# A change to a kernel

A Trainium2 kernel in Tile. Each change is traced through the code before it is run; then its result is given, and at the end why.

## The inputs

From the reference program:

~~~python
D_MODEL = 2048
BATCH = 1
SEQ = 256
DEPTH = 1
HEAD_DIM = 128
ATTN_Q_HEADS = 16
ATTN_KV_HEADS = 4
ATTN_GROUP = ATTN_Q_HEADS // ATTN_KV_HEADS
IDX_HEADS = 16
IDX_DIM = 64
TOPK_MAX = 256
Q_BLOCK = 128
RET_HEADS = 8
RET_QK_DIM = 128
RET_V_DIM = 256
RET_CHUNK = 128
ROPE_BASE = 10000.0
D_FF = 4 * D_MODEL
EPS = 1e-6
ATTN_W = ATTN_Q_HEADS * HEAD_DIM
KV_W = ATTN_KV_HEADS * HEAD_DIM
IDX_Q_W = IDX_HEADS * IDX_DIM
RET_QK_W = RET_HEADS * RET_QK_DIM
RET_V_W = RET_HEADS * RET_V_DIM
IN_SPLITS = (ATTN_W, KV_W, KV_W, IDX_Q_W, IDX_DIM, IDX_HEADS,
             RET_QK_W, RET_QK_W, RET_V_W, RET_V_W, D_MODEL, D_MODEL)
D_IN = ATTN_W + 2 * KV_W + IDX_Q_W + IDX_DIM + IDX_HEADS + 2 * RET_QK_W + 2 * RET_V_W + 2 * D_MODEL
kernel_name = "hybrid_dsa_retention_gated_block"
_drawn_inputs = setup_inputs
def setup_inputs(seed: int = 0) -> dict:
    key = jax.random.key(seed)
    ks = jax.random.split(key, 14)
    def w(k, shape, fan_in):
        return jax.random.normal(k, shape, jnp.float32) * fan_in ** -0.5
    def gain(k, shape):
        return 1.0 + 0.02 * jax.random.normal(k, shape, jnp.float32)
    return {
        "x": jax.random.normal(ks[0], (BATCH, SEQ, D_MODEL), jnp.float32),
        "ln1_g": gain(ks[1], (DEPTH, D_MODEL)),
        "w_in": w(ks[2], (DEPTH, D_MODEL, D_IN), D_MODEL),
        "q_norm_g": gain(ks[3], (DEPTH, HEAD_DIM)),
        "k_norm_g": gain(ks[4], (DEPTH, HEAD_DIM)),
        "ret_gn_g": gain(ks[5], (DEPTH, RET_V_W)),
        "ret_gn_b": 0.02 * jax.random.normal(ks[6], (DEPTH, RET_V_W), jnp.float32),
        "w_up_attn": w(ks[7], (DEPTH, ATTN_W, D_MODEL), ATTN_W),
        "w_up_ret": w(ks[8], (DEPTH, RET_V_W, D_MODEL), RET_V_W),
        "w_out": w(ks[9], (DEPTH, D_MODEL, D_MODEL), D_MODEL),
        "ln2_g": gain(ks[10], (DEPTH, D_MODEL)),
        "w_ff1": w(ks[11], (DEPTH, D_MODEL, D_FF), D_MODEL),
        "w_ff2": w(ks[12], (DEPTH, D_FF, D_MODEL), D_FF),
    }
def setup_inputs(seed=0):
    import zlib
    import numpy as np
    out = dict(_drawn_inputs(seed))
    spreads = {}
    factors = {'ln1_g': 2.672,
     'q_norm_g': 8.0,
     'k_norm_g': 8.0,
     'ret_gn_g': 8.0,
     'ret_gn_b': 8.0,
     'ln2_g': 9.87}
    for name, (base, spread) in spreads.items():
        noise = np.random.default_rng([zlib.crc32(name.encode()), seed]).standard_normal(out[name].shape)
        drawn = base * np.exp(spread * noise) if base else spread * noise
        out[name] = __import__('jax').numpy.asarray(drawn.astype(out[name].dtype))
    for name, factor in factors.items():
        out[name] = (out[name] * factor).astype(out[name].dtype)
    return out
~~~

## The kernel

This version passes the check below. Parts that the changes do not touch are left out, as marked.

~~~python
import math
from contextlib import ExitStack
import numpy as np
import concourse.bass as bass
import concourse.tile as tile
from concourse import mybir
from concourse._compat import with_exitstack
F32 = mybir.dt.float32
F32R = mybir.dt.float32r
I32 = mybir.dt.int32
AF = mybir.ActivationFunctionType
ALU = mybir.AluOpType
AX = mybir.AxisListType
P = 128
D = 2048
S = 256
T = S // P
DK = D // P
BN = 512
HD = 128
NKV = 4
GRP = 4
IH = 16
ID = 64
RH = 8
RD = 128
RV = 256
DFF = 4 * D
KC, HC = 4, 2
FG = 8
NG = DFF // (FG * P)
TOPK = min(256, S // 4)
EPS = 1e-6
BIG = 1e30
GONE = -3e38
OFF_AQ, OFF_AK, OFF_AV, OFF_IQ = 0, 2048, 2560, 3072
OFF_RQ, OFF_RK, OFF_RV, OFF_RG, OFF_GA, OFF_GB = 4176, 5200, 6224, 8272, 10320, 12368
IN = 368
IW = 3 * IN
C_ID = 0
C_CM = 128
C_DEC = 256
C_END = 2304
def constants():
    f = np.float32
    c = np.zeros((P, C_END), f)
    c[:, C_ID:C_ID + P] = np.eye(P, dtype=f)
    i = np.arange(P)
    c[:, C_CM:C_CM + P] = np.where(i[None, :] <= i[:, None], f(-BIG), f(-2 * BIG))
    lg = np.log(1.0 - np.exp2(-5.0 - np.arange(RH))).astype(f)
    diff = (i[None, :] - i[:, None]).astype(f)
    for h in range(RH):
        own, far = (np.exp((lg[h] * d).astype(np.float64)).astype(f) for d in (np.maximum(diff, 0), diff + f(P)))
        d = C_DEC + 2 * h * P
        c[:, d:d + P], c[:, d + P:d + 2 * P] = np.where(diff >= 0, own, f(0)), far
    inv = (10000.0 ** (-np.arange(0, RD, 2, dtype=np.float64) / RD)).astype(f)
    ang = (np.arange(S, dtype=f)[:, None] * inv[None, :]).astype(f).astype(np.float64)
    cos, sin = np.cos(ang).astype(f), np.sin(ang).astype(f)
    tab = np.zeros((P, 2, T, 2, RD), f)
    for k, sc in enumerate((f(1), f(RD ** -0.5))):
        for t in range(T):
            cs, sn = cos[t * P:(t + 1) * P] * sc, sin[t * P:(t + 1) * P] * sc
            tab[:, k, t, 0] = np.concatenate([cs, cs], 1)
            tab[:, k, t, 1] = np.concatenate([-sn, sn], 1)
    return c, tab.reshape(P, -1)
def stream():
    b = []
    def cols(key, off, n):
        b.extend(((key, i), "w_in", 0, DK, off + i * BN, BN) for i in range(n))
# ... lines 70 to 92 left out
HK = DK // 2
QUARTERS = {"A": (0, 0), "B": (0, 1), "C": (HK, 1), "D": (HK, 0)}
X11, X12, X22, G5, G6, G3, G7, X21 = 0, 1, 2, 3, 4, 5, 6, 6
PRODUCTS = ((X11, "A"), (G5, "A"), (G7, "B"), (G3, "C"), (G6, "C"), (X12, "D"), (X22, "D"))
ORDER = (0, 1, 3, 2, 4, 5, 6)
SUMS = {3: ("A", "B", 0), 6: ("A", "B", 1), 9: ("B", "C", 0), 12: ("B", "C", 1),
        15: ("C", "A", 0), 18: ("C", "A", 1), 22: ("D", "C", 0), 25: ("D", "C", 1)}
F2_HALVES = (1, 0)
def merged(g):
    f = iter([("F2", g - 1, i, h, s) for i in range(D // BN) for h in F2_HALVES for s in range(KC // HC)])
    out = []
    for n, p in enumerate(ORDER):
        for h in range(HK // KC):
            out += [("Q", g, n, h, s) for s in range(KC // HC)]
            if g > 1 or (n, h) > (0, 0):
                out.append(next(f))
        if p == 4:
            out.append(next(f))
    return out + list(f)
PAIR = (("UR", 0), ("UR", 1))
PARTS = ((0, 1, 2), (3,))
BESIDE = {"GA": "UA", "GB": "RG"}
def beside(key, u):
    f = iter([((BESIDE[key], 2 * u + i), h, s) for i in (1, 0) for h in range(DK // KC) for s in range(KC // HC)])
    begin = (key, u) == ("GA", 0)
    out = [next(f) for _ in range(4 if begin else 0)]
    for n, p in enumerate(ORDER):
        for h in range(HK // KC):
            out += [("Q", (key, u), n, h, s) for s in range(KC // HC)]
            if not begin or 2 * n + h not in (0, 10, 13):
                out.append(next(f))
        if p == 4:
            out.append(next(f))
    return out + list(f)
@with_exitstack
def block_kernel(ctx, tc, cst, rot, xt, gains, w, x, ret_gn_g, ret_gn_b, out):
    nc = tc.nc
    x, out = x[0], out[0]
    cp = ctx.enter_context(tc.tile_pool(name="cp", bufs=1))
    wp = ctx.enter_context(tc.tile_pool(name="wp", bufs=1))
    rp = ctx.enter_context(tc.tile_pool(name="rp", bufs=1, side="right"))
    sp = ctx.enter_context(tc.tile_pool(name="sp", bufs=1, side="right"))
    px = ctx.enter_context(tc.tile_pool(name="px", bufs=1, side="right"))
    ap = [ctx.enter_context(tc.tile_pool(name="a0", bufs=1)), tc.alloc_tile_pool(name="a1", bufs=1, reuse_waits="tile")]
    ep = tc.alloc_tile_pool(name="ep", bufs=1, side="right", reuse_waits="tile")
    dp = ctx.enter_context(tc.tile_pool(name="dp", bufs=1, space=bass.MemoryType.DRAM))
    PS = {}
    def banks(**n):
        for pool in reversed(list(PS.values())):
            pool.release()
        PS.clear()
        for name, bufs in n.items():
            PS[name] = tc.alloc_tile_pool(name=name + str(len(uid)), bufs=bufs, space=bass.MemoryType.PSUM, reuse_waits="tile")
        uid.append(0)
    uid = [0]
    ONE = dict(pm=4, pt=2, pa=2)
    TWO = dict(pf=4, pq=3, pt=1)
    THREE = dict(pt=1, pq=3, pf=4)
    banks(**ONE)
    W_NORM, W_SOFT, W_GN = 3, 5, 7
    n_stg, n_mid, n_sm = 8, {"ep": 12, "e4": 20}, 24
    late = {"ep": ep, "stg": ep}
    n_stage = [0]
    def nm(s):
        uid[0] += 1
        return f"{s}_{uid[0]}"
    def stage(shape=(P, BN)):
        n_stage[0] += 1
        pool, bufs = (late["stg"], 2) if n_stage[0] % 4 == 0 and "stg" in late else (sp, n_stg - 2)
        return pool.tile(list(shape), F32, tag="stg", name=nm("stg"), bufs=bufs)
    def mid(shape, dtype=F32):
        return late["ep"].tile(list(shape), dtype, tag="mid", name=nm("mid"), bufs=n_mid[late["ep"].name])
    def small(w):
        return sp.tile([P, w], F32, tag="small", name=nm("small"), bufs=n_sm)
    def psum_t():
        return PS["pt"].tile([P, BN], F32, tag="pt", name=nm("pt"))
    def psum_a():
        return PS["pa"].tile([P, BN], F32, tag="pa", name=nm("pa"))
    def act_pair(slot):
        a = ap[slot].tile([P, DK, 2, S], F32R, tag="act", name=nm("act"))
        return a[:, :, 0, :], a[:, :, 1, :], a
    work = []
    def step():
        for g in list(work):
            if next(g, work) is work:
                work.remove(g)
    def drain():
        while work:
            step()
    gT = cp.tile([P, 2 * DK + 2], F32, name="gT")
    nc.scalar.dma_start(gT, gains)
    g1, g2 = gT[:, 0:DK], gT[:, DK:2 * DK]
    gq, gk = gT[:, 2 * DK:2 * DK + 1], gT[:, 2 * DK + 1:2 * DK + 2]
    xts = px.tile([P, DK, S], F32, tag="big2", name="xts")
    nc.scalar.dma_start(xts[:, :1, :], xt[:, :1, :])
    xsb = [stage() for _ in range(T * 4)]
    csb = cp.tile([P, C_DEC], F32, name="csb")
    ident = csb[:, C_ID:C_ID + P]
    cmk = csb[:, C_CM:C_CM + P]
    warm = cp.tile([P, P], F32, name="warm")
    nc.vector.memset(warm, 0.0)
    wps = psum_a()
    for _ in range(11):
        nc.tensor.matmul(wps[:, :P], warm, warm, start=True, stop=True)
    wout = small(8)
    nc.scalar.activation(wout, warm[:, :8], AF.Copy)
    nc.vector.memset(warm, 1.0)
    at, B, use, off = {}, {}, [], 0
    for key, name, _, nk, _, n in stream():
        B[key] = (nk, n)
        for h in range(nk // KC):
            at[key, h] = (w[off:off + KC * P * n].rearrange("(p c n) -> p c n", p=P, c=KC), n)
            if name != "w_ff2" and key[0] not in QUARTERS and key[0] not in BESIDE.values() and key not in PAIR:
                use += [(z, h, s) for s in range(KC // HC) for z in {("AK", 0): (), ("I", 0): (("AK", 0), key)}.get(key, (key,))]
            off += KC * P * n
        if key == ("RG", 3):
            use += [z for gate in BESIDE for u in range(2) for z in beside(gate, u)]
# ... lines 210 to 214 left out
    def tile_of(item):
        if item[0] == "Q":
            return (PRODUCTS[ORDER[item[2]]][1], item[1], item[3]), 0
        if item[0] == "F2":
            return item[:4], 0
        return item[0], item[1]
    def sum_of(item):
        if item[0] == "Q":
            one = SUMS.get(4 * item[2] + 2 * item[3] + item[4])
            if one:
                return [((x, item[1], one[2]), 0) for x in one[:2]]
        return []
# ... lines 227 to 239 left out
    def ring(key):
        return key[0][0] in BESIDE.values() or (key[0][0] == "F2" and key[0][1] < NG - 1)
    LOAD_AHEAD, SPLIT_AHEAD = 8, 2
    HT = KC // HC
    XROWS = (3, 5, 6, 7)
    def load(i):
# ... lines 246 to 250 left out
        else:
            pool, tag, bufs = rp, "raw", 4
            if key[0][0] in QUARTERS:
                phase = type(key[0][1])
                quarter[phase] = quarter.get(phase, 0) + 1
                if (quarter[phase] - 1) % 6 >= 4:
                    pool, tag, bufs = late["f2"], "rawb", 2
            r = raws[key] = pool.tile([P, KC, BN], F32, tag=tag, name=nm("raw"), bufs=bufs)
        if i >= 2 * DK // KC:
            nc.sync.dma_start(r[:, :, :n], src)
        elif i % 2:
            (one, n0), k = at[loads[i - 1]], i // 2 * KC
            pieces = ((0, 1), (1, 1), (2, 2)) if i == 1 else ((0, 2), (2, 2))
            for c0, c in pieces:
                if k + c0:
# ... lines 266 to 273 left out
    def split(i):
        item = use[i]
        key, h = tile_of(item), item[-1]
        raw, n = raws[key], at[key][1]
        if sum_of(item):
            one, two = (raws[z] for z in sum_of(item))
            nc.vector.tensor_tensor(one, one, two, op=ALU.add)
        pool, bufs = wp, 3
        if i % 4 == 3 and "f1" in late and (late["f1_to"] is None or i < late["f1_to"]):
            pool, bufs = late["f1"], 1
            fourth.add(i)
        hi = pool.tile([P, HC, BN], F32R, tag="whi", name=nm("whi"), bufs=bufs)
        lo = pool.tile([P, HC, BN], F32R, tag="wlo", name=nm("wlo"), bufs=bufs)
        for c0, nk in ((0, 1), (1, 1)) if i < 4 else ((0, HC),):
            src = raw[:, h * HC + c0:h * HC + c0 + nk, :n]
            a, b = hi[:, c0:c0 + nk, :n], lo[:, c0:c0 + nk, :n]
            nc.scalar.activation(a, src, AF.Copy)
            nc.vector.tensor_tensor(b, src, a.bitcast(F32), op=ALU.subtract)
        parts[i] = (hi, lo)
    def room(i):
        return not ring(loads[i]) or second_w[0] - n_second[0] // HT < 2
    def depth(i):
        j = i + (3 - i) % 4
        return SPLIT_AHEAD + (j in fourth or (j == i + 3 and "f1" in late and (late["f1_to"] is None or j < late["f1_to"])))
    def ahead(i):
        for _ in range(2):
            while next_load[0] < len(loads) and first_use[next_load[0]] <= i + LOAD_AHEAD and room(next_load[0]):
                load(next_load[0])
                next_load[0] += 1
            while next_split[0] < min(len(use), i + depth(i) + 1):
                n_second[0] += ring(tile_of(use[next_split[0]]))
                split(next_split[0])
                next_split[0] += 1
    def weights(what):
        i = now[0]
        assert use[i] == what, (use[i], what)
        now[0] += 1
        ahead(i)
        return parts.pop(i)
    def run_block(key, act, before=None, ps=None, k0=0, k1=None):
        nk, n = B[key]
        ps = ps or [PS["pm"].tile([P, BN], F32, tag="pm", name=nm("pm")) for _ in range(T)]
        for k in range(k0, k1 or nk):
            if k % HC == 0:
                ws = weights((key, k // KC, k % KC // HC))
            if before:
                before(k)
            step()
            products(ps, [p[:, :n] for p in (ws[0][:, k % HC], ws[1][:, k % HC])], [act(k, t) for t in range(T)], k == 0, k == nk - 1)
        return [p[:, :n] for p in ps]
    def products(ps, ws, xs, first, last, skip=False):
        hi, lo = ws
        for p, (h, l) in zip(ps, xs):
            d = p[:, :hi.shape[-1]]
            nc.tensor.matmul(d, h, hi, start=first, stop=False, skip_group_check=skip)
            nc.tensor.matmul(d, h, lo, start=False, stop=False, skip_group_check=skip)
            nc.tensor.matmul(d, l, hi, start=False, stop=last, skip_group_check=skip)
    def of(a):
        return lambda k, t: tuple(z[:, k, t * P:(t + 1) * P] for z in a[:2])
    def rsqrt(v, n, mul):
        a, y, u = small(n), small(n), small(n)
        nc.vector.tensor_scalar(a, v, mul, EPS, op0=ALU.mult, op1=ALU.add)
        nc.vector.tensor_scalar(y.bitcast(I32), a.bitcast(I32), -0.5, float(0x5F3759DF), op0=ALU.mult, op1=ALU.add)
        for _ in range(3):
            nc.vector.tensor_tensor(u, y, y, op=ALU.mult)
            nc.vector.scalar_tensor_tensor(u, u, -0.5, a, op0=ALU.mult, op1=ALU.mult)
            nc.vector.scalar_tensor_tensor(y, u, 1.5, y, op0=ALU.add, op1=ALU.mult)
        return y
    def split_into(act, k0, nk, t, ps):
        src = ps.rearrange("p (c i) -> p c i", c=nk)
        hi = act[0][:, k0:k0 + nk, t * P:(t + 1) * P]
        lo = act[1][:, k0:k0 + nk, t * P:(t + 1) * P]
        nc.scalar.activation(hi, src, AF.Copy)
        nc.vector.tensor_tensor(lo, src, hi.bitcast(F32), op=ALU.subtract)
    def transpose_in(act, k0, t, src, wait=2):
        for _ in range(wait):
            yield
        ps = psum_t()
        for c in range(4):
            nc.tensor.transpose(ps[:, c * P:(c + 1) * P], src[:, c * P:(c + 1) * P], ident)
        split_into(act, k0, 4, t, ps)
    hT = act_pair(0)
    ss1 = small(T * 4)
    def prepare(k):
        for c in range(k + 2 if k else 0, min(k + 3, DK)):
            g, src = g1[:, c:c + 1], xts[:, c, :]
            nc.scalar.activation(hT[0][:, c, :], src, AF.Copy, scale=g)
            nc.vector.scalar_tensor_tensor(hT[1][:, c, :], src, g, hT[0][:, c, :].bitcast(F32),
                                           op0=ALU.mult, op1=ALU.subtract)
    def squares(k):
        if k == 6:
            nc.sync.dma_start(csb, cst[:, :C_DEC])
        for i in {8: (0, 1), 10: (2, 3), 11: (4, 5), 13: (6, 7)}.get(k, ()):
            nc.scalar.activation(xsb[i], xsb[i], AF.Square, accum_out=ss1[:, i:i + 1])
    psK, psI = ([PS["pm"].tile([P, BN], F32, tag="pm", name=nm("pm")) for _ in range(T)] for _ in range(2))
    for k in range(0, DK, HC):
        run_block(("AK", 0), of(hT), before=lambda c: (prepare(c), squares(c)), ps=psK, k0=k, k1=k + HC)
        psI = run_block(("I", 0), of(hT), ps=psI, k0=k, k1=k + HC)
    ss = small(T)
    nc.vector.tensor_reduce(ss, ss1.rearrange("p (t i) -> p t i", t=T), axis=AX.X, op=ALU.add)
    r1 = cp.tile([P, T], F32, name="r1")
    nc.vector.tensor_copy(r1, rsqrt(ss, T, 1.0 / D))
    rows = [r1[:, t:t + 1] for t in range(T)]
    rho = cp.tile([P, 1], F32, name="rho")
    nc.vector.reciprocal(rho, rows[0])
    nc.vector.tensor_tensor(rho, rho, rows[1], op=ALU.mult)
    def evict(dst, ps, t, func=AF.Copy):
        nc.scalar.activation(dst, ps, func, scale=rows[t])
    def evicted(ps, t):
        a = stage()
        evict(a, ps, t)
        return a
    def head_squares(ps):
        hs = small(4 * T)
        for t in range(T):
            sq = stage()
            for h in range(4):
                c = slice(h * HD, (h + 1) * HD)
                nc.scalar.activation(sq[:, c], ps[t][:, c], AF.Square, scale=rows[t], accum_out=hs[:, 4 * t + h:4 * t + h + 1])
        return hs
    def scaled_heads(ps, hs):
        r = rsqrt(hs, 4 * T, 1.0 / HD)
        for t in range(T):
            z = r[:, 4 * t:4 * t + 4]
            late["scaled_r"] = nc.vector.tensor_scalar(z, z, rows[t], None, op0=ALU.mult).ins
        yield
        normed = []
        for t in range(T):
            a = stage()
            for h in range(4):
                c = slice(h * HD, (h + 1) * HD)
                nc.scalar.activation(a[:, c], ps[t][:, c], AF.Copy, scale=r[:, 4 * t + h:4 * t + h + 1])
            normed.append(a)
        return normed
    def row_heads(tiles):
        hs = small(4 * T)
        for t, a in enumerate(tiles):
            sq = stage()
            nc.scalar.activation(sq, a, AF.Square)
            nc.vector.tensor_reduce(hs[:, 4 * t:4 * t + 4], sq.rearrange("p (h d) -> p h d", h=4), axis=AX.X, op=ALU.add)
# ... lines 414 to 420 left out
    def heads_T(norm, dsts, g, wait):
        tiles = yield from norm
        for _ in range(wait):
            yield
        for t, a in enumerate(tiles):
            pst = psum_t()
            for h in range(4):
                nc.tensor.transpose(pst[:, h * P:(h + 1) * P], a[:, h * P:(h + 1) * P], ident)
            pst, dst = pst.rearrange("p (h i) -> p h i", h=4), dsts[t]
            if isinstance(dst, list):
                nc.scalar.activation(dst[0], pst, AF.Copy, scale=g)
                nc.vector.scalar_tensor_tensor(dst[1], pst, g, dst[0].bitcast(F32), op0=ALU.mult, op1=ALU.subtract)
            else:
                nc.scalar.activation(dst, pst, AF.Copy, scale=g)
            yield
    kT = ep.tile([P, NKV, S], F32, tag="kT", name="kT")
    vv = px.tile([P, 2, T, NKV * HD], F32R, tag="big2", name="vv")
    work.append(heads_T(row_heads([evicted(psK[t], t) for t in range(T)]), [kT[:, :, t * P:(t + 1) * P] for t in range(T)], gk, 2 * W_NORM))
    iqs = ep.tile([P, T, IW], F32, tag="big", name="iqs")
    for i in range(3):
        ps = run_block(("I", i), of(hT)) if i else psI
        for t in range(T):
            evict(iqs[:, t, i * IN:(i + 1) * IN], ps[t], t)
    mb = []
    def indexer():
        ik2 = mid([P, T, 2, ID])
        iw = cp.tile([P, T, IH], F32, name="iw")
        nc.vector.tensor_copy(ik2, iqs[:, :, IH * ID:IH * ID + ID].unsqueeze(2).to_broadcast([P, T, 2, ID]))
        nc.vector.tensor_scalar(iw, iqs[:, :, IH * ID + ID:IW], IH ** -0.5, None, op0=ALU.mult)
        iqT = ep.tile([P, IH // 2, S], F32, tag="a1", name="iqT")
        ikT = mid([P, S])
        yield
        for c in range(0, IH // 2, 2):
            ps = psum_t()
            for a in range(2):
                for t in range(T):
                    nc.tensor.transpose(ps[:, (2 * a + t) * P:(2 * a + t + 1) * P], iqs[:, t, (c + a) * P:(c + a + 1) * P], ident)
            nc.scalar.activation(iqT[:, c:c + 2, :], ps.rearrange("p (a s) -> p a s", a=2), AF.Copy)
            yield
        ps = psum_t()
        for t in range(T):
            nc.tensor.transpose(ps[:, t * P:(t + 1) * P], ik2[:, t].rearrange("p a b -> p (a b)"), ident)
        nc.vector.tensor_copy(ikT, ps[:, :S])
        yield
        yield
        def logits(t, h0):
            n = (t + 1) * P
            per = BN // n
            banks = [z() for z in (psum_a, psum_t) for _ in range(2)]
            for a in range(2 * per):
                for e in range(2):
                    c = a % per * n
                    nc.tensor.matmul(banks[a // per * 2 + e][:, c:c + n],
                                     iqT[e * ID:(e + 1) * ID, h0 // 2 + a, t * P:(t + 1) * P],
                                     ikT[e * ID:(e + 1) * ID, :n], start=True, stop=True)
            rl = [stage() for _ in banks]
            for r, b in zip(rl, banks):
                nc.scalar.activation(r, b, AF.Relu)
            return [rl[a // per * 2 + e][:, a % per * n:(a % per + 1) * n] for a in range(2 * per) for e in range(2)]
        sc = [mid([P, (t + 1) * P]) for t in range(T)]
        for t, h0 in ((0, 0), (1, 0), (1, IH // 2)):
            heads = logits(t, h0)
            yield
            for h, src in enumerate(heads, h0):
                if h == 0:
                    nc.vector.tensor_scalar(sc[t], src, iw[:, t, h:h + 1], None, op0=ALU.mult)
                else:
                    nc.vector.scalar_tensor_tensor(sc[t], src, iw[:, t, h:h + 1], sc[t], op0=ALU.mult, op1=ALU.add)
                if h % 4 == 3:
# ... lines 490 to 502 left out
        for t in range(T):
            n = (t + 1) * P
            m = ep.tile([P, n], F32, tag=f"mb{t}", name=f"mb{t}")
# ... lines 506 to 518 left out
    def attend(j, ps, hs):
        qT = [mid([P, GRP, P]), [mid([P, GRP, P], F32R) for _ in range(2)]]
        yield
        yield from heads_T(scaled_heads(ps, hs), qT, gq, W_NORM + (j == 0))
        for t in range(T):
            work.append(attend_tile(j, t, qT[t]))
    def attend_tile(j, t, qT):
        while len(mb) < T:
            yield
        if "keys" not in late:
            keys = late["keys"] = ep.tile([P, 2, NKV, S], F32R, tag="a1", name="keys")
            nc.scalar.activation(keys[:, 0], kT, AF.Copy)
            with tc.issue_after(late["scaled_r"]):
                nc.vector.tensor_tensor(keys[:, 1], kT, keys[:, 0].bitcast(F32), op=ALU.subtract)
            yield
        keys = late["keys"]
        n = (t + 1) * P
        per = BN // n
        mx, sm = small(GRP), small(GRP)
        scs = []
        for h0 in range(0, GRP, per):
            s = mid([P, per, n])
            ps = psum_a()
            for a in range(per):
                d = ps[:, a * n:(a + 1) * n]
                if t:
                    products([d], [keys[:, z, j, :] for z in range(2)], [[z[:, h0 + a, :] for z in qT]], True, True)
                else:
                    nc.tensor.matmul(d, qT[:, h0 + a, :], kT[:, j, :n], start=True, stop=True)
            nc.vector.tensor_tensor(s, ps.rearrange("p (a s) -> p a s", a=per),
                                    mb[t].unsqueeze(1).to_broadcast([P, per, n]), op=ALU.add)
            m, z = mx[:, h0:h0 + per], sm[:, h0:h0 + per]
            nc.vector.tensor_reduce(m, s, axis=AX.X, op=ALU.max)
            nc.vector.tensor_scalar(m, m, -scale, None, op0=ALU.mult)
            for a in range(per):
                nc.scalar.activation(s[:, a, :], s[:, a, :], AF.Exp, bias=m[:, a:a + 1], scale=scale,
                                     accum_out=z[:, a:a + 1])
            nc.vector.reciprocal(z, z)
            nc.vector.tensor_tensor(s, s, z.unsqueeze(2).to_broadcast([P, per, n]), op=ALU.mult)
            scs.append(s)
            yield
        for _ in range(W_SOFT):
            yield
        pTs = []
        for c in range(t + 1):
            ps = psum_t()
            for h in range(GRP):
                nc.tensor.transpose(ps[:, h * P:(h + 1) * P], scs[h // per][:, h % per, c * P:(c + 1) * P], ident)
            pT = [mid([P, BN], F32R) for _ in range(2)]
            nc.scalar.activation(pT[0], ps, AF.Copy)
            nc.vector.tensor_tensor(pT[1], ps, pT[0].bitcast(F32), op=ALU.subtract)
            pTs.append(pT)
            yield
        yield
        po = psum_a()
        for c, pT in enumerate(pTs):
            products([po], pT, [tuple(vv[:, a, c, j * HD:(j + 1) * HD] for a in range(2))], c == 0, c == t)
        split_into(oT, GRP * j, GRP, t, po)
    for j in range(NKV):
        ps = run_block(("AQ", j), of(hT))
        hs = head_squares(ps)
        if j:
            drain()
        work.append(attend(j, ps, hs))
    rqkd = dp.tile([P, 2, 2, T, BN], F32, name="rqkd")
    mgd, sgbd, sgd = (dp.tile([P, T, D], F32, name=z) for z in ("mgd", "sgbd", "sgd"))
    late["n_rot"] = late["scaled"] = 0
    def rotated(a, t, which, i):
        last = (which, i) == (1, 1)
        for _ in range(6 if which == i == 0 else 2 * t if last else 0):
            yield
        b, c = stage(), stage()
        av, cv = (z.rearrange("p (h s d) -> p h s d", h=4, s=2) for z in (a, c))
        tb = late["rtab"][:, which, t]
        nc.vector.tensor_tensor(b.rearrange("p (h d) -> p h d", h=4), a.rearrange("p (h d) -> p h d", h=4),
                                tb[:, 0].unsqueeze(1).to_broadcast([P, 4, RD]), op=ALU.mult)
        yield
        for s in range(2):
            nc.vector.tensor_tensor(cv[:, :, s, :], av[:, :, 1 - s, :],
                                    tb[:, 1, s * 64:(s + 1) * 64].unsqueeze(1).to_broadcast([P, 4, 64]), op=ALU.mult)
        late["n_rot"] += last
        yield
        nc.vector.tensor_tensor(b, b, c, op=ALU.add)
        yield
        for _ in range(3):
            yield
        pst = psum_t()
        for h in range(4):
            nc.tensor.transpose(pst[:, h * P:(h + 1) * P], b[:, h * P:(h + 1) * P], ident)
        nc.scalar.activation(c, pst, AF.Copy)
        nc.gpsimd.dma_start(rqkd[:, which, i, t], c)
    def forms_h():
        diag, ps = stage((P, P)), psum_t()
        nc.vector.tensor_scalar(diag, ident, rho, None, op0=ALU.mult)
        nc.tensor.matmul(ps[:, :P], warm, diag, start=True, stop=True)
        ratio = e2.tile([P, P], F32, name="ratio")
        nc.scalar.activation(ratio, ps[:, :P], AF.Copy)
        yield
        X2 = late["X2"] = gp.tile([P, 2, HK, P], F32, tag="g3", name="X2")
        X1, tmp = (e2.tile([P, HK, P], F32, name=nm("X1")) for _ in range(2))
        def whole(d, t, half):
            hi, lo = (hT[a][:, half * HK:half * HK + HK, t * P:(t + 1) * P].bitcast(F32) for a in range(2))
            nc.vector.tensor_tensor(d, hi, lo, op=ALU.add)
        def put(g, d, a, b):
            nc.vector.tensor_tensor(d, a, b, op=ALU.subtract)
            nc.scalar.activation(g[0], d, AF.Copy)
            yield
            nc.vector.tensor_tensor(g[1], d, g[0].bitcast(F32), op=ALU.subtract)
            for _ in range(5):
                yield
        for half in range(2):
            whole(X2[:, half], 1, half)
            yield
            for q in range(0, HK, 4):
                z = X2[:, half, q:q + 4]
                nc.vector.tensor_tensor(z, z, ratio.unsqueeze(1).to_broadcast([P, 4, P]), op=ALU.mult)
                yield
        late["X2 made"] = True
        whole(X1, 0, 0)
        for _ in range(2):
            yield
        yield from put([G[:, 2, a] for a in range(2)], tmp, X2[:, 0], X1)
        yield from put([G[:, 0, a] for a in range(2)], tmp, X2[:, 0], X2[:, 1])
        yield from put([G[:, 1, a] for a in range(2)], X1, X1, tmp)
        whole(tmp, 0, 1)
        for _ in range(2):
            yield
        while late["scaled"] < 4:
            yield
        late["G3"] = gp.tile([P, 2, HK, P], F32R, tag="g3", name="G3")
        yield from put([late["G3"][:, a] for a in range(2)], tmp, tmp, X1)
        late["forms"] = True
    def scaled(b):
        assert late["X2 made"]
        late["scaled"] = b + 1
        z = late["X2"][:, b // 2, b % 2 * 4:b % 2 * 4 + 4]
        hi, lo = (hT[a][:, 4 * b:4 * b + 4, P:] for a in range(2))
        nc.scalar.activation(hi, z, AF.Copy)
        nc.vector.tensor_tensor(lo, z, hi.bitcast(F32), op=ALU.subtract)
    for which, key in ((0, "RQ"), (1, "RK")):
        for i in range(2):
            last = (which, i) == (1, 0)
            ps = run_block((key, i), of(hT), before=(lambda k: scaled(k // 4 - 1) if k in (4, 8, 12) else None) if last else None)
            if which == i == 0:
                drain()
                ep.release()
                gp = tc.alloc_tile_pool(name="gp", bufs=1, reuse_waits="tile")
                spare = [gp.tile([P, HC, BN], F32R, tag=z, name="spare_" + z) for z in ("whi", "wlo")]
                G = gp.tile([P, 3, 2, HK, P], F32R, name="G")
                late["stg"] = e2 = tc.alloc_tile_pool(name="e2", bufs=1, side="right", reuse_waits="tile")
                del late["stg"]
                late["rtab"] = e2.tile([P, 2, T, 2, RD], F32, name="rtab")
                late["rawc"] = px.tile([P, 2, KC, BN], F32, tag="big2", name="rawc")
                nc.gpsimd.dma_start(late["rtab"].rearrange("p a b c d -> p (a b c d)"), rot)
            for t in range(T):
                work.append(rotated(evicted(ps[t], t), t, which, i))
            if which == i == 0:
                work.append(forms_h())
            if last:
                scaled(3)
                rows[1] = rows[0]
# ... lines 680 to 683 left out
    def form_h(f, k):
        if f == G3:
            return tuple(late["G3"][:, a, k, :] for a in range(2))
        if f >= G5:
            f -= f > G3
            return tuple(G[:, f - G5, a, k, :] for a in range(2))
        t, k0 = {X11: (0, 0), X12: (0, HK), X22: (1, HK)}[f]
        return tuple(hT[a][:, k0 + k, t * P:(t + 1) * P] for a in range(2))
    def first(item, b, e, form, put):
        _, g, n, h, s = item
# ... lines 694 to 698 left out
        if own:
            b[p] = PS["pq"].tile([P, BN], F32, tag="pq", name=nm("pq"))
# ... lines 701 to 706 left out
        if p in (0, 1, 2):
            e[p] = stage()
            nc.scalar.activation(e[p], b[p], AF.Copy)
        elif p == 4:
            e["u"] = stage()
            add(e["u"], b[2], e[0], ALU.subtract)
            add(e[2], e["u"], e[2], ALU.subtract)
# ... lines 714 to 721 left out
    def branch(item, act):
        (_, i), h, s = item
        ws = weights(item)
        step()
        if (h, s) == (0, 0):
            acc[i] = [PS["pf"].tile([P, BN], F32, tag="pf", name=nm("pf")) for _ in range(T)]
        for c in range(HC):
            k = h * KC + s * HC + c
            products(acc[i], (ws[0][:, c], ws[1][:, c]), [act(k, t) for t in range(T)], k == 0, k == DK - 1)
    def gated(u, done, ready):
        for t, i in list(ready):
            if done[i] == DK // HC:
                z = ready.pop((t, i))
                nc.vector.tensor_tensor(z, acc[2 * u + i][t], z, op=ALU.mult)
                nc.gpsimd.dma_start(mgd[:, t, (2 * u + i) * BN:(2 * u + i + 1) * BN], z)
    def silu(i):
        for t in range(T):
            z = stage()
            evict(z, acc[i][t], t, AF.Sigmoid)
            nc.vector.scalar_tensor_tensor(z, acc[i][t], rows[t], z, op0=ALU.mult, op1=ALU.mult)
            nc.gpsimd.dma_start(sgd[:, t, i * BN:(i + 1) * BN], z)
    for gate, u in ((z, u) for z in BESIDE for u in range(2)):
        b, e, ready, done = {}, {}, {}, [0, 0]
        def put(*ys):
            for (t, i), z, src in ys:
                evict(z, src, t, AF.Sigmoid)
                if gate == "GA":
                    ready[t, i] = z
                else:
                    nc.gpsimd.dma_start(sgbd[:, t, (2 * u + i) * BN:(2 * u + i + 1) * BN], z)
        for item in beside(gate, u):
            if item[0] == "Q":
                if "f2" not in late:
                    while late["n_rot"] < T or "forms" not in late:
                        step()
                    e2.release()
                    late["f2"] = e3 = tc.alloc_tile_pool(name="e3", bufs=1, side="right", reuse_waits="tile")
                first(item, b, e, form_h, put)
            else:
                branch(item, of(oT if gate == "GA" else hT))
                i = item[0][1] - 2 * u
                done[i] += 1
# ... lines 764 to 774 left out
    late["ep"] = late["stg"] = e4 = tc.alloc_tile_pool(name="e4", bufs=1, side="right", reuse_waits="tile")
    rqT = e4.tile([P, RH, S], F32, tag="rqT", name="rqT")
    rk = px.tile([P, RH * (S + 2 * P)], F32, tag="big2", name="rk")
    rkT = rk[:, :RH * S].rearrange("p (h s) -> p h s", h=RH)
    dec = rk[:, RH * S:].rearrange("p (h z i) -> p h z i", h=RH, z=2)
    def split_pair(dst, src):
        nc.scalar.activation(dst[0], src, AF.Copy)
        nc.vector.tensor_tensor(dst[1], src, dst[0].bitcast(F32), op=ALU.subtract)
    def decayed(j, am):
        h0 = 2 * j
        for _ in range(16 if j == 0 else 1):
            yield
        psA = [psum_a() for _ in range(T)]
        for t, ps in enumerate(psA):
            n = S - t * P
            for a in range(2):
                nc.tensor.matmul(ps[:, a * n:(a + 1) * n], rkT[:, h0 + a, t * P:(t + 1) * P], rqT[:, h0 + a, t * P:], start=True, stop=True)
        for t, ps in enumerate(psA):
            w = T - t
            z = stage()[:, :2 * w * P]
            four = lambda y: y.rearrange("p (a z i) -> p a z i", a=2, z=w)
            nc.vector.tensor_tensor(four(z), four(ps[:, :2 * w * P]), dec[:, h0:h0 + 2, :w], op=ALU.mult)
            split_pair(am[t], z)
    def retain(j, gb, rv, sg, am):
        for _ in range(2):
            yield
        ys = []
        for t in range(T):
            psy = psum_a()
            for a in range(2):
                c = slice(a * RV, (a + 1) * RV)
                for u in range(t + 1):
                    m = slice((a * (T - u) + t - u) * P, (a * (T - u) + t - u + 1) * P)
                    products([psy[:, c]], [v[:, c] for v in rv[u]], [[z[:, m] for z in am[u]]], u == 0, u == t)
            y = stage()
            nc.scalar.activation(y, psy, AF.Copy)
            ys.append(y)
            yield
        yield from normed(j, ys, gb, sg)
    def normed(j, ys, gb, sg):
# ... lines 815 to 826 left out
        for t in range(T):
# ... lines 828 to 835 left out
            nc.vector.tensor_tensor(y, y, sg[t], op=ALU.mult)
            work.append(transpose_in(rT, 4 * j, t, y, W_GN))
    for j in range(4):
        if j < 2:
            i = j
            for t in range(T):
                for which, dst in enumerate((rqT, rkT)):
                    nc.gpsimd.dma_start(dst[:, 4 * i:4 * i + 4, t * P:(t + 1) * P], rqkd[:, which, i, t].rearrange("p (h s) -> p h s", h=4))
            nc.gpsimd.dma_start(dec[:, 4 * i:4 * i + 4], cst[:, C_DEC + 8 * i * P:C_DEC + 8 * (i + 1) * P].rearrange("p (h z d) -> p h z d", h=4, z=2))
        gb, sg = [], []
        for src in (ret_gn_g, ret_gn_b):
            g = mid([P, BN])
            nc.gpsimd.dma_start(g, src[:, j * BN:(j + 1) * BN].to_broadcast([P, BN]))
            gb.append(g)
        for t in range(T):
            z = mid([P, BN])
            nc.gpsimd.dma_start(z, sgd[:, t, j * BN:(j + 1) * BN])
            sg.append(z)
        am = [[mid([P, BN], F32R) for _ in range(2)]]
# ... lines 855 to 867 left out
    def gates(i):
        ms = [mid([P, BN]) for _ in range(T)]
        for t, m in enumerate(ms):
            nc.gpsimd.dma_start(m, mgd[:, t, i * BN:(i + 1) * BN])
            nc.gpsimd.dma_start(sgb[:, t, i * BN:(i + 1) * BN], sgbd[:, t, i * BN:(i + 1) * BN])
        return ms
    for _, i in PAIR:
        if pair:
            sgb = px.tile([P, T, D], F32, tag="big2", name="sgb")
# ... lines 877 to 879 left out
    for i in range(4):
        ms = mss[i] if i in pair else gates(i)
        ps = run_block(("UR", i), of(rT), ps=pair.get(i), k0=len(PARTS[0]) * KC if i in pair else 0)
        for t, m in enumerate(ms):
            g = sgb[:, t, i * BN:(i + 1) * BN]
# ... lines 885 to 887 left out
    x2 = px.tile([P, T, D], F32, tag="big2", name="x2")
# ... lines 889 to 894 left out
    late["f1"] = ctx.enter_context(tc.tile_pool(name="f1", bufs=1, reuse_waits="tile"))
    late["f2"] = ctx.enter_context(tc.tile_pool(name="f2", bufs=1, side="right", reuse_waits="tile"))
    late["stg"] = late["f2"]
    sums = dp.tile([P, T, D], F32, name="sums")
    ss2 = cp.tile([P, T * 4], F32, name="ss2")
    xf = late["f1"].tile([P, 2, len(PRODUCTS), HK, P], F32R, tag="xf", name="xf")
    xr = [late["f2"].tile([P, T, HK, P], F32, tag="rawb", name=nm("xr"), bufs=2) for _ in range(2)]
    def both(i, src, n=1, cols=slice(None)):
        hi, lo = (xf[:, a, i:i + n, cols, :] for a in range(2))
        nc.scalar.activation(hi, src, AF.Copy)
        nc.vector.tensor_tensor(lo, src, hi.bitcast(F32), op=ALU.subtract)
    def next_norm(i):
        xs = []
        for t in range(T):
            a = stage()
            nc.scalar.activation(a, x2[:, t, i * BN:(i + 1) * BN], AF.Copy, scale=rs[:, t:t + 1])
            xs.append(a)
        yield
        half, c0 = divmod(4 * i, HK)
        for k in range(0, 4, 2):
            ps = psum_t()
            for c in range(2):
                for t in range(T):
                    nc.tensor.transpose(ps[:, (2 * c + t) * P:(2 * c + t + 1) * P], xs[t][:, (k + c) * P:(k + c + 1) * P], ident)
            for c in range(2):
                nc.scalar.activation(xr[half][:, :, c0 + k + c, :], ps[:, c * S:(c + 1) * S].rearrange("p (t s) -> p t s", t=T),
                                     AF.Copy, scale=g2[:, 4 * i + k + c:4 * i + k + c + 1])
            yield
        for t in range(T):
            both(((X11, X21), (X12, X22))[half][t], xr[half][:, t:t + 1, c0:c0 + 4, :], 1, slice(c0, c0 + 4))
    def forms():
        late["rawc"] = px.tile([P, 2, KC, BN], F32, tag="big2", name="rawc")
# ... lines 927 to 930 left out
        for _ in range(5):
# ... lines 932 to 934 left out
        for _ in range(5):
# ... lines 936 to 938 left out
        for _ in range(5):
# ... lines 940 to 942 left out
    for i in range(4):
        ps = run_block(("O", i), of(mT))
        for t in range(T):
            z = x2[:, t, i * BN:(i + 1) * BN]
            nc.vector.tensor_tensor(z, ps[t], z, op=ALU.add)
            junk = stage()
            nc.scalar.activation(junk, z, AF.Square, accum_out=ss2[:, 4 * t + i:4 * t + i + 1])
            nc.scalar.dma_start(sums[:, t, i * BN:(i + 1) * BN], z)
        if i == 2:
            ss = small(T)
            nc.vector.tensor_reduce(ss, ss2.rearrange("p (t i) -> p t i", t=T)[:, :, :3], axis=AX.X, op=ALU.add)
            rs = cp.tile([P, T], F32, name="rs")
# ... lines 955 to 959 left out
    q2 = cp.tile([P, T], F32, name="q2")
    def norm_end():
        yield from next_norm(3)
        yield from forms()
        ss = small(T)
        nc.vector.tensor_reduce(ss, ss2.rearrange("p (t i) -> p t i", t=T), axis=AX.X, op=ALU.add)
        rec = small(T)
        nc.vector.reciprocal(rec, rs)
        nc.vector.tensor_tensor(rec, rec, rsqrt(ss, T, 1.0 / D), op=ALU.mult)
        nc.vector.tensor_tensor(q2, rec, rec, op=ALU.mult)
    work.append(norm_end())
    def squared(y, src):
        nc.scalar.activation(y, src, AF.Relu)
        nc.scalar.activation(y, y, AF.Square)
        return y
    def put(*new):
        for (t, i), z, src in new:
            ys[t, i] = squared(z, src)
        for (t, i), _, _ in new:
            hidden(g, t, i)
    def form(f, k):
        return tuple(xf[:, a, f, k, :] for a in range(2))
    def hidden(g, t, i):
        work.append(transpose_in([z[:, g % 2 * FG:] for z in hid[:2]], 4 * i, t, ys.pop((t, i))))
    blocks = ((X11, X21), (X12, X22))
    ys = {}
    for i in (1, 0):
        ps = run_block(("F1", i), lambda k, t: form(blocks[k // HK][t], k % HK))
        for t in range(T):
            ys[t, i] = squared(stage(), ps[t])
            if i:
                hidden(0, t, i)
# ... lines 992 to 996 left out
    def last_block(ws, h, s):
# ... lines 998 to 1002 left out
        for t, cols, items in ends:
            ps, z = (z[t][:, cols] for z in (acc[i], acc["x", i]))
            if cols.start:
                ps = PS["pq"].tile([P, BN], F32, tag="pq", name=nm("pq"))[:, cols]
# ... lines 1007 to 1013 left out
    def second(item):
        _, g, i, h, s = item
        ws = weights(item)
        step()
        if (h, s) == (F2_HALVES[0], 0):
            acc[i] = [PS["pf"].tile([P, BN], F32, tag="pf", name=nm("pf")) for _ in range(T)]
            if g == NG - 1:
                acc["x", i] = [stage() for _ in range(T)]
                for t in range(T):
                    nc.sync.dma_start(acc["x", i][t], sums[:, t, i * BN:(i + 1) * BN])
# ... lines 1024 to 1031 left out
        if (h, s) == (F2_HALVES[-1], HT - 1):
            for t in range(T):
                if g < NG - 1:
                    z = late["f2"].tile([P, BN], F32, tag="ev", name=nm("ev"), bufs=2)
                    nc.scalar.activation(z, ps[t], AF.Copy, scale=q2[:, t:t + 1])
                    nc.gpsimd.dma_start(sums[:, t, i * BN:(i + 1) * BN], z, accum_op=ALU.add)
                else:
                    z = acc["x", i][t]
                    nc.vector.scalar_tensor_tensor(z, ps[t], q2[:, t:t + 1], z, op0=ALU.mult, op1=ALU.add)
# ... lines 1041 to 1043 left out
    for g in range(1, NG):
        b, e = {}, {}
        for item in merged(g):
            if item[0] == "F2":
                second(item)
            else:
                first(item, b, e, form, put)
    while now[0] < len(use):
        second(use[now[0]])
    banks()
_INS = ["x", "ret_gn_g", "ret_gn_b"]
_OUTS = [((1, S, D), "float32")]
def kernel(**inputs):
# ... lines 1057 to 1062 left out
    tiles = []
    for _, name, k0, nk, c0, n in stream():
# ... lines 1065 to 1069 left out
    for name, a in named:
        a = np.ascontiguousarray(a)
        arrays[f"in_{name}_dram"] = a
        args.append(nc.dram_tensor(f"in_{name}_dram", a.shape, mybir.dt.from_np(a.dtype), kind="ExternalInput").ap())
    for i, (shape, dtype) in enumerate(_OUTS):
        dt = mybir.dt.from_np(np.dtype(dtype))
        args.append(nc.dram_tensor(f"out_{i}_dram", shape, dt, kind="ExternalOutput").ap())
    with tile.TileContext(nc) as tc:
# ... lines 1078 to 1082 left out
~~~

## The check

Each version is built for the chip and then run in the instruction-level simulator with its race detector on. The run must end, and the outputs must be finite and agree with the reference within bounds. A version can fail by a data race, a semaphore race, a deadlock, NaN or inf, wrong values, a read of memory that it has not written, or a refusal by the build. The simulator fills memory that was never written with NaN and refuses most reads of bytes that still belong to an earlier tile. Tile gives a tile its slot at its first write; tiles of one tag take their slots in the order in which the code first writes them, while other ready work may be reordered; a deadlock over slots is found when the kernel is built.

## Change 1, to the kernel above

~~~diff
--- before.py
+++ after.py
@@ -8,6 +8,7 @@
 F32 = mybir.dt.float32
 F32R = mybir.dt.float32r
 I32 = mybir.dt.int32
+U16 = mybir.dt.uint16
 AF = mybir.ActivationFunctionType
 ALU = mybir.AluOpType
 AX = mybir.AxisListType
@@ -149,7 +150,7 @@
     TWO = dict(pf=4, pq=3, pt=1)
     THREE = dict(pt=1, pq=3, pf=4)
     banks(**ONE)
-    W_NORM, W_SOFT, W_GN = 3, 5, 7
+    W_NORM, W_SOFT, W_GN, W_CROSS = 3, 5, 7, 8
     n_stg, n_mid, n_sm = 8, {"ep": 12, "e4": 20}, 24
     late = {"ep": ep, "stg": ep}
     n_stage = [0]
@@ -345,6 +346,10 @@
         lo = act[1][:, k0:k0 + nk, t * P:(t + 1) * P]
         nc.scalar.activation(hi, src, AF.Copy)
         nc.vector.tensor_tensor(lo, src, hi.bitcast(F32), op=ALU.subtract)
+    def interleaved(a):
+        return a.bitcast(U16).rearrange("p (j h) -> p h j", h=2)
+    def planes(a):
+        return a.bitcast(U16).rearrange("p (h j) -> p h j", h=2)
     def transpose_in(act, k0, t, src, wait=2):
         for _ in range(wait):
             yield
@@ -600,13 +605,14 @@
         yield
         nc.vector.tensor_tensor(b, b, c, op=ALU.add)
         yield
-        for _ in range(3):
-            yield
-        pst = psum_t()
-        for h in range(4):
-            nc.tensor.transpose(pst[:, h * P:(h + 1) * P], b[:, h * P:(h + 1) * P], ident)
-        nc.scalar.activation(c, pst, AF.Copy)
-        nc.gpsimd.dma_start(rqkd[:, which, i, t], c)
+        halves, turned = stage(), stage()
+        nc.scalar.activation(planes(halves), interleaved(b), AF.Copy)
+        nc.scalar.dma_start_transpose(turned.bitcast(U16).rearrange("p (c r) -> p c r", r=P), halves.bitcast(U16))
+        for _ in range(W_CROSS):
+            yield
+        z = stage()
+        nc.scalar.activation(interleaved(z), planes(turned), AF.Copy)
+        nc.gpsimd.dma_start(rqkd[:, which, i, t], z)
     def forms_h():
         diag, ps = stage((P, P)), psum_t()
         nc.vector.tensor_scalar(diag, ident, rho, None, op0=ALU.mult)
~~~

### Trace

1. The diff, hunk by hunk.
   - `U16 = mybir.dt.uint16`: a new dtype name.
   - `W_CROSS = 8`: a new wait constant, in generator steps.
   - `interleaved(a)` and `planes(a)`: two views of a [128, 512] fp32 tile as uint16 [128, 2, 512].
   - `rotated`: three yields, one `psum_t()` tile, four PE transposes and one ACT copy into `c` go away. In come three more `stage()` tiles of tag "stg" (`halves`, `turned`, `z`), an ACT copy into planes, a `nc.scalar.dma_start_transpose`, eight yields, an ACT copy back, and the same DMA to `rqkd`, now from `z`.

2. Do the views give the right numbers? Each fp32 word j of `b` is uint16 elements 2j and 2j+1. `interleaved(b)` [p, h, j] is element 2j+h, and `planes(halves)` [p, h, j] is element 512h+j. Low halves therefore sit at 0..511 and high halves at 512..1023. ScalarE computes in fp32 and every value is at most 65535, so uint16 to fp32 to uint16 is exact. The same pair in reverse rebuilds each word, so no float rounding enters.

3. Does the transposed layout match the old one? The source is [128, 1024], the destination [128, 8, 128]. Taken blockwise, out[p, c, r] = in[r, 128c+p]. Blocks 0..3 are the low halves of heads 0..3 and blocks 4..7 the high halves. After the merge z[p, 128h+r] = b[r, 128h+p], which is what the four PE transposes put in `pst`. The values agree.

4. Are the operands legal? The DMA transpose has a 2-byte dtype, an SBUF destination, 128 partitions (a multiple of 16) and the HWDGE path through ACT, as the Trainium skill's page on DMA (bandwidth and descriptors) asks. All transposes printed in this diff come from ACT, so they form one stream. The ACT copies are SBUF to SBUF, so the PSUM write-dtype rule is not touched. Nothing here is found at fault on the printed lines.

5. Which waits left with the removed block? The PE read of `b` and the ACT read of `pst` disappear together with their tile. The new chain is `b` to `halves` (ACT), to `turned` (DMA), to `z` (ACT), to `rqkd` (DMA), all through tiles whose accesses are tracked. No untracked access is added.

6. How many "stg" slots exist here? `stage` picks `(late["stg"], 2) if n_stage[0] % 4 == 0 and "stg" in late else (sp, n_stg - 2)`. In the RQ/0 trip `del late["stg"]` runs before `evicted(ps[t], t)`. From then until e4 is made, "stg" is absent from `late`, so every stage comes from `sp` with 8 - 2 = 6 slots. Previously two tiles in lockstep used a0, a1, b0, b1, c0, c1: at most six.

7. At which step does each generator act? `run_block` calls `step()` once per k, 16 per block, and nothing from the append of RQ/0's generators to the RK/0 block steps more. For (which, i) = (0, 0), both t:
   - calls 1 to 6: the six initial yields;
   - call 7: writes `b`;
   - call 8: writes `c`, last use of `a`;
   - call 9: `b` += `c`, last use of `c`;
   - call 10: writes `halves` and `turned`, then the first of eight yields;
   - calls 10 to 17: the eight yields;
   - call 18: writes `z`.

   Block RQ/1 supplies calls 1 to 16, so calls 17 and 18 fall on k = 0 and k = 1 of RK/0. Formerly the generator ended at call 13, inside RQ/1.

8. How many are live during RQ/1? After call 7: a0, a1, b0, b1. Call 8 for t = 0 adds c0 (five) and frees a0; t = 1 adds c1 (five) and frees a1. Call 9 leaves b0, b1. Call 10 passes through h0, t0, h1, t1 with at most four at once, and leaves turned0 and turned1. `forms_h` took its `diag` at its first call beside a0 and a1, and that one dies early. No shortage so far.

9. What happens across the next boundary? After RQ/1, `evicted` writes a0' and a1' for (0, 1) while turned0 and turned1 are still unread: four live. At step 17 the old generators only yield. The new ones have no initial wait (`6 if which == i == 0 else 2 * t if last else 0` gives 0), so they write b0' and b1': six live, all slots taken.

10. Can `z` get a slot at step 18? `for g in list(work)` visits the list in order: old t = 0, old t = 1, `forms_h`, new t = 0, new t = 1. So the next first write of tag "stg" is z0, the seventh tile. The release of each holder:
   - turned0 is last read by the write of z0 itself;
   - turned1 is last read by the write of z1, a later first write of the tag;
   - a0' and a1' are last read by the writes of c0' and c1', which come after z0 and z1;
   - b0' and b1' are held until `halves'` is made, which needs the add with c0' and c1'.

   Could reordering rescue it? First writes of one tag keep code order, so c0' cannot take a slot ahead of z0, and no slot is free for it either. Every holder waits on z0 or on something behind it, and z0 waits for a holder. The cycle is closed on every schedule, whatever the DMA latency.

11. Could an unseen line break the count? The lines left out after the RK/0 branch come later than step 18 in code order. `scaled` is called at k = 4, 8 and 12 of RK/0 and takes no stage. Between step 17 and z0 nothing printed releases a "stg" tile.

12. Weighing. Values, layout and operand rules closed. The slot count did not: z0 of RQ/0 needs a seventh buffer in a six-slot tag, with all six holders released only behind it. The forecast is a deadlock over "stg" slots, found when the kernel is built.

Verdict before the run: it deadlocks (chance of passing: 4 in 100).

### Result

The version deadlocked.

~~~text
DeadlockException: Deadlock detected!
Tile rk_5490 (needed by I-5495, InstDMACopy from kernel.py::850) is waiting for a slot of tag 'big2' of pool 'px' (bufs=1); all of that tag's slots are held by rawc_2453.
Tile stg_488_2663 (needed by I-2664, InstActivation from kernel.py::614) is waiting for a slot of tag 'stg' of pool 'sp' (bufs=6); all of that tag's slots are held by stg_467_2570, stg_469_2574, stg_477_2638, stg_478_2640, stg_484_2651, stg_486_2654.
Tile whi_567_3106 (needed by I-3108, InstActivation from kernel.py::291) is waiting for a slot of tag 'whi' of pool 'gp' (bufs=1); all of that tag's slots are held by whi_551_3020.
Tile raw_625_3396 (needed by I-3397, InstDMACopy from kernel.py::261) is waiting for a slot of tag 'raw' of pool 'rp' (bufs=4); all of that tag's slots are held by raw_533_2921, raw_540_2961, raw_543_2979, raw_548_3013.
Tile whi_557_3041 (needed by I-3043, InstActivation from kernel.py::291) is waiting for a slot of tag 'whi' of pool 'wp' (bufs=3); all of that tag's slots are held by whi_541_2963, whi_544_2981, whi_549_3016.
If the tiles on a line above must be live at the same time, raise bufs= for their tag or give some of them another tag.
  line 1083, in kernel: with tile.TileContext(nc) as tc:
~~~

## Trying a fix

Step 10 found this fault. stg_488 is z0. Its six holders are turned (467, 469), a' (477, 478) and b' (484, 486). The tail must write both z before RQ/1 ends, at call 16. `W_CROSS = 8` puts them at call 18; 6 is the largest value that fits.

~~~diff
--- before.py
+++ after.py
@@ -151,5 +151,5 @@
     THREE = dict(pt=1, pq=3, pf=4)
     banks(**ONE)
-    W_NORM, W_SOFT, W_GN, W_CROSS = 3, 5, 7, 8
+    W_NORM, W_SOFT, W_GN, W_CROSS = 3, 5, 7, 6
     n_stg, n_mid, n_sm = 8, {"ep": 12, "e4": 20}, 24
     late = {"ep": ep, "stg": ep}
~~~

The six yields end calls 10 to 15, and call 16 writes z0 and z1 while only the turned pair is held. Both are released before RK/0 needs its tiles, and the later rotations start at once and end by call 12. The peak stays below six. The remaining risks are the RK/1 tail, which runs beside GA and the left-out lines of `first`, and a fault of the transpose itself that the build failure hid. Chance of passing: 82 in 100.

The patched version passed the check.

The pass confirms that a shorter wait cures the deadlock for the check, giving up two steps between transpose and merge. The patched version was not run on a chip. "6 is the largest value that fits" holds for RQ/1's 16 calls only: at call 17 the old generators step first, so 7 also fits by count, and "must write both z before RQ/1 ends" is too strict: both need only come before the new generators' first writes at call 17. "Start at once" is false for RK/1's t = 1, which waits `2 * t` steps. Beside GA, "The peak stays below six" rests on left-out lines of `first`; there the pass shows only that the slots suffice.

## Why change 1 failed

When all slots of its tag are held, a late first write is safe only if some holder is released by code that waits neither for it nor for a later first write of the tag. The rule of slots first written in code order comes from the check's text. Before the change, `c` was reused for the transposed copy, so nothing after the add took a "stg" slot, and RQ/0's generators ended at call 13, inside RQ/1's block.

On a chip. The build stops while the instructions are being ordered, so no program exists and nothing reaches a chip.

The trace in hindsight. The real cause was reached. Steps 6 to 10 decided it, and they hold. The result settles the doubt of step 11: no unseen line freed a slot before `z`. The blockwise layout of step 3 was not tested by the failing build. The patched version keeps the views and the transpose as the change wrote them, and its pass supports that layout.

To carry over. When a generator in a stepped work list gains a late `stage()` tile and a long wait, count the tag's live tiles across the next block's start, including those of newly appended generators. Check that the late tile's first write does not need a slot that only it or a later first write can release.
